# A change to a kernel

A Trainium2 kernel in Tile. Each change is traced through the code before it is run; then its result is given, and at the end why.

## The inputs

From the reference program:

~~~python
D_MODEL = 1024
BATCH = 1
SEQ = 1024
DEPTH = 2
CHUNK = 64
N_EVEN = (DEPTH + 1) // 2
N_ODD = DEPTH // 2
EPS = 1e-6
S5_WIDTH = D_MODEL
S5_GROUP = 16
S5_GROUPS = S5_WIDTH // S5_GROUP
S5_STATE = 64
RET_HEADS = 8
RET_DK = D_MODEL // (2 * RET_HEADS)
RET_DV = D_MODEL // RET_HEADS
RET_QK = RET_HEADS * RET_DK
RET_WIDTH = RET_HEADS * RET_DV
ROPE_BASE = 10000.0
AB_IN = 2 * S5_WIDTH + 2 * RET_QK + 2 * RET_WIDTH
AB_MIX = S5_WIDTH + RET_WIDTH
CONV_WIDTH = D_MODEL
CONV_K = 31
C_IN = 3 * CONV_WIDTH
kernel_name = 'hybrid_s5_retention_conformer_conv'
_drawn_inputs = setup_inputs
def setup_inputs(seed: int = 0) -> dict:
    key = jax.random.key(seed)
    ks = jax.random.split(key, 24)
    f32 = jnp.float32
    nrm = lambda k, shape, s: jax.random.normal(k, shape, f32) * s
    G, N, H = S5_GROUPS, S5_STATE, S5_GROUP
    a_re = -0.5 + nrm(ks[4], (N_EVEN, G, N), 0.01)
    a_im = math.pi * jnp.arange(N, dtype=f32)[None, None, :] + nrm(ks[5], (N_EVEN, G, N), 0.01)
    log_dt = jax.random.uniform(ks[6], (N_EVEN, G), f32, math.log(1e-3), math.log(1e-1))
    return {
        'x': nrm(ks[0], (BATCH, SEQ, D_MODEL), 1.0),
        'norm_g': 1.0 + nrm(ks[1], (DEPTH, D_MODEL), 0.01),
        'final_g': 1.0 + nrm(ks[2], (D_MODEL,), 0.01),
        'w_in_ab': nrm(ks[3], (N_EVEN, D_MODEL, AB_IN), D_MODEL ** -0.5),
        's5_a_re': a_re,
        's5_a_im': a_im,
        's5_log_dt': log_dt,
        's5_b_re': nrm(ks[7], (N_EVEN, G, N, H), (2.0 * H) ** -0.5),
        's5_b_im': nrm(ks[8], (N_EVEN, G, N, H), (2.0 * H) ** -0.5),
        's5_c_re': nrm(ks[9], (N_EVEN, G, H, N), (2.0 * N) ** -0.5),
        's5_c_im': nrm(ks[10], (N_EVEN, G, H, N), (2.0 * N) ** -0.5),
        's5_d': nrm(ks[11], (N_EVEN, S5_WIDTH), 1.0),
        's5_glu_w': nrm(ks[12], (N_EVEN, S5_WIDTH, S5_WIDTH), S5_WIDTH ** -0.5),
        's5_glu_b': nrm(ks[13], (N_EVEN, S5_WIDTH), 0.01),
        'w_out_ab': nrm(ks[14], (N_EVEN, AB_MIX, D_MODEL), AB_MIX ** -0.5),
        'w_in_c': nrm(ks[15], (N_ODD, D_MODEL, C_IN), D_MODEL ** -0.5),
        'conv_w': nrm(ks[16], (N_ODD, CONV_K, CONV_WIDTH), CONV_K ** -0.5),
        'conv_b': nrm(ks[17], (N_ODD, CONV_WIDTH), 0.01),
        'conv_ln_g': 1.0 + nrm(ks[18], (N_ODD, CONV_WIDTH), 0.01),
        'conv_ln_b': nrm(ks[19], (N_ODD, CONV_WIDTH), 0.01),
        'w_out_c': nrm(ks[20], (N_ODD, CONV_WIDTH, D_MODEL), CONV_WIDTH ** -0.5),
    }
def setup_inputs(seed=0):
    import zlib
    import numpy as np
    out = dict(_drawn_inputs(seed))
    spreads = {}
    factors = {'norm_g': 5.542,
     'final_g': 30.85,
     's5_a_re': 64.0,
     's5_a_im': 50.504,
     's5_log_dt': 51.168,
     's5_b_re': 64.0,
     's5_b_im': 64.0,
     's5_c_re': 64.0,
     's5_c_im': 64.0,
     's5_glu_b': 8.0,
     'conv_b': 8.0,
     'conv_ln_g': 49.534,
     'conv_ln_b': 47.93}
    for name, (base, spread) in spreads.items():
        noise = np.random.default_rng([zlib.crc32(name.encode()), seed]).standard_normal(out[name].shape)
        drawn = base * np.exp(spread * noise) if base else spread * noise
        out[name] = __import__('jax').numpy.asarray(drawn.astype(out[name].dtype))
    for name, factor in factors.items():
        out[name] = (out[name] * factor).astype(out[name].dtype)
    return out
~~~

## The kernel

This version passes the check below. Parts that the changes do not touch are left out, as marked.

~~~python
import math
from contextlib import ExitStack
import numpy as np
import concourse.bass as bass
import concourse.tile as tile
from concourse import mybir
from concourse.masks import make_identity
F32 = mybir.dt.float32
F32R = mybir.dt.float32r
I32 = mybir.dt.int32
AF = mybir.ActivationFunctionType
ALU = mybir.AluOpType
PSUM = bass.MemoryType.PSUM
DRAM = bass.MemoryType.DRAM
P = 128
D = 1024
T = 1024
KB = 8
HALF = 512
NH = 8
EPS = 1e-6
CONV_K = 31
MAGIC = 12582912.0
V_NG0, V_NG1, V_FG, V_GLUB, V_CB, V_LNG, V_LNB = range(7)
class Trunk:
    def __init__(self, ctx, tc, A, out, dbg=None):
        self.ctx, self.tc, self.nc, self.A, self.out = ctx, tc, tc.nc, A, out
        self.dbg = dbg or {}
    def pool(self, name, bufs=1, space=None, stack=None):
        kw = {"space": space} if space is not None else {}
        return (stack or self.ctx).enter_context(self.tc.tile_pool(name=name, bufs=bufs, **kw))
    def bank(self, name, aux=True):
        p = self.ps_aux if aux else self.ps_mm
        return p.tile([P, HALF], F32, name=name, tag="aux" if aux else "mm")
    def vec(self, which, kb):
        return self.vecs[:, which * KB + kb: which * KB + kb + 1]
    def plan(self):
        A = self.A
        seq = [(A["w_ab"][nb], f"u{nb}") for nb in range(8)]
        seq += [(A["w_ab"][nb], f"g{nb}") for nb in range(8, 24)]
        for p in range(4):
            seq += [(A["w_ab"][28 + p], f"k{p}"), (A["w_ab"][24 + p], f"q{p}")]
            seq += [(A["w_v"][2 * p + i], f"v{p}_{i}") for i in range(2)]
        seq += [(A["w_glu"][nb], f"glu{nb}") for nb in range(8)]
        def wo(h):
            return [q for nb in range(8) for q in ((A["w_out"][nb], f"wos{nb}_{h}"),
                                                   (A["w_out"][8 + nb], f"wor{nb}_{h}"))]
        def ab(h):
            return [q for nb in range(8) for q in ((A["w_c"][8 + nb], f"cb{nb}_{h}"),
                                                   (A["w_c"][nb], f"ca{nb}_{h}"))]
        seq += wo(0) + ab(0) + wo(1) + ab(1)
        seq += [(A["w_c"][16 + nb], f"cg{nb}_{h}") for h in range(2) for nb in range(8)]
        seq += [(A["w_out_c"][nb], f"woc{nb}_{h}") for h in range(2) for nb in range(8)]
        self.wseq, self.wissued, self.wgot = seq, {}, 0
    def wnext(self, name, ahead=2):
        assert self.wseq[self.wgot][1] == name, (self.wseq[self.wgot][1], name)
        for i in range(self.wgot, min(self.wgot + ahead + 1, len(self.wseq))):
            if i not in self.wissued:
                self.wissued[i] = self.wload(*self.wseq[i])
        self.wgot += 1
        return self.wissued.pop(self.wgot - 1)
    def wload(self, src, name):
        nc = self.nc
        wf = self.wp.tile([P, D], F32, name=f"wf_{name}", tag="wf", bufs=3)
        nc.sync.dma_start(wf[:], src.rearrange("p k n -> p (k n)"))
        wh = self.wp.tile([P, KB, P], F32R, name=f"wh_{name}", tag="wh", bufs=3)
        wl = self.wp.tile([P, KB, P], F32R, name=f"wl_{name}", tag="wl", bufs=3)
        fl = "p k n -> p (k n)"
        nc.scalar.copy(wh[:].rearrange(fl), wf[:])
        nc.gpsimd.tensor_tensor(wl[:].rearrange(fl), wf[:], wh[:].rearrange(fl).bitcast(F32),
                                op=ALU.subtract)
        return wh, wl
    def mm3(self, ps, w, kb, x, start, stop):
        nc = self.nc
        wh, wl = w
        xh, xl = x
        nc.tensor.matmul(ps, wh[:, kb, :], xh, start=start, stop=False)
        nc.tensor.matmul(ps, wh[:, kb, :], xl, start=False, stop=False)
        nc.tensor.matmul(ps, wl[:, kb, :], xh, start=False, stop=stop)
    def gemm(self, ps, w, xs):
        for kb in range(KB):
            self.mm3(ps, w, kb, (xs[kb][0][:], xs[kb][1][:]), kb == 0, kb == KB - 1)
    def op_tile(self, pool, tag, name):
        return pool.tile([P, HALF], F32R, name=name, tag=tag)
    def run(self):
        tc, nc, A = self.tc, self.nc, self.A
        self.ps_mm = self.pool("ps_mm", 3, PSUM)
        self.cp = self.pool("cp")
        self.wp = self.pool("wp")
        self.opA = self.pool("opA", 16)
        self.dram = self.pool("dram", 1, DRAM)
        self.vecs = self.cp.tile([P, 7 * KB], F32, name="vecs")
        nc.sync.dma_start(self.vecs[:], A["vecs"])
        self.ident = self.cp.tile([P, P], F32, name="ident")
        make_identity(nc, self.ident)
        self.ones = self.cp.tile([P, P], F32, name="ones")
        nc.vector.memset(self.ones[:], 1.0)
        self.epst = self.cp.tile([P, 1], F32, name="epst")
        nc.vector.memset(self.epst[:], EPS)
        dt = lambda n, shape: self.dram.tile(shape, F32, name=n)
# ... lines 101 to 117 left out
    def layer0_front(self, st):
        tc, nc, A = self.tc, self.nc, self.A
# ... lines 120 to 122 left out
        ev = self.pool("ev", 1, stack=early)
# ... lines 124 to 127 left out
        acc = ev.tile([P, T], F32, name="sqacc")
        for kb in range(KB):
            xt = ev.tile([P, T], F32, name=f"x_{kb}", tag="xin", bufs=2)
            nc.sync.dma_start(xt[:], A["xT"][kb])
            g = self.vec(V_NG0, kb)
            sq = acc if kb == 0 else ev.tile([P, T], F32, name=f"sq_{kb}", tag="sq", bufs=2)
# ... lines 134 to 146 left out
        self.R = self.mid.tile([P, T], F32, name="R0")
        for h in range(2):
            c = slice(h * HALF, (h + 1) * HALF)
            self.rstd(self.R[:, c], [acc[:, c]], ev, f"r0_{h}")
        rt = self.bank("rt_ps")
        for b in range(8):
            nc.tensor.matmul(rt[:, b:b + 1], acc[:, b * P:(b + 1) * P], self.ones[:, 0:1],
                             start=True, stop=True)
        self.Rtok = self.cp.tile([P, 8], F32, name="Rtok")
        rs = ev.tile([P, 8], F32, name="rts")
        nc.scalar.activation(rs[:], rt[:, :8], AF.Sqrt, scale=1.0 / D, bias=self.epst[:])
        nc.vector.reciprocal(self.Rtok[:], rs[:])
        self.s5_params(sp, ev)
        early.close()
        self.s5 = self.pool("s5w", 1, stack=st)
        def scaled(nb, w, name, cb):
            for h in range(2):
                ps = self.bank(f"mm_{name}_{h}", aux=False)
                self.gemm(ps[:], w, xs[h])
                cb(h, ps)
        def u_block(nb, w):
            ut = uv.tile([P, 8, P], F32, name=f"ut_{nb}", tag="ut", bufs=2)
            def evac(h, ps):
                r = self.R[:, h * HALF:(h + 1) * HALF]
                nc.vector.tensor_tensor(ut[:, :, h * 64:(h + 1) * 64],
                                        ps[:].rearrange("p (m j) -> p j m", j=8),
                                        r.rearrange("p (m j) -> p j m", j=8), op=ALU.mult)
            scaled(nb, w, f"u{nb}", evac)
            nc.sync.dma_start(self.u_d[nb * P:(nb + 1) * P], ut[:])
        def gate_block(nb, w, dst):
            gt = uv.tile([P, T], F32, name=f"gt_{nb}", tag="ut", bufs=2)
            def evac(h, ps):
                c = slice(h * HALF, (h + 1) * HALF)
                nc.vector.tensor_tensor(gt[:, c], ps[:], self.R[:, c], op=ALU.mult)
                nc.scalar.activation(gt[:, c], gt[:, c], AF.Silu)
            scaled(nb, w, f"g{nb}", evac)
            k = nb % 8
            nc.sync.dma_start(dst[k * P:(k + 1) * P], gt[:])
        for nb in range(8):
            u_block(nb, self.wnext(f"u{nb}"))
        for nb in range(8, 24):
            if nb % 2 == 0:
                self.s5_batch((nb - 8) // 2)
            gate_block(nb, self.wnext(f"g{nb}"), self.gs_d if nb < 16 else self.gr_d)
    def rstd(self, dst, parts, pool, name, eps=True):
        nc = self.nc
        ps = self.bank(f"{name}_ps")
        n = len(parts)
        for i, a in enumerate(parts):
            nc.tensor.matmul(ps[:], self.ones[:], a, start=i == 0, stop=i == n - 1)
        s = pool.tile([P, HALF], F32, name=f"{name}_s", tag="rstd_s", bufs=1)
        nc.scalar.activation(s[:], ps[:], AF.Sqrt, scale=1.0 / D, bias=self.epst[:])
        nc.vector.reciprocal(dst, s[:])
    def s5_params(self, sp, tp):
        nc, A = self.nc, self.A
        v = nc.vector
        n_ = [0]
        NP = 32
        def t(shape=(NP,), dt=F32, keep=None):
            n_[0] += 1
            if keep:
                return sp.tile([P, *shape], dt, name=keep)
            return tp.tile([P, *shape], dt, name=f"s5t{n_[0]}", tag=f"s5t_{'x'.join(map(str, shape))}_{dt}",
                           bufs=8)
        def ts(o, a, s1, op0, s2=None, op1=None):
            if s2 is None:
                v.tensor_scalar(o[:], a, s1, None, op0=op0)
            else:
                v.tensor_scalar(o[:], a, s1, s2, op0=op0, op1=op1)
            return o
        def tt(o, a, b, op, eng=v):
            eng.tensor_tensor(o, a, b, op=op)
        def load(name, shape, pool=sp):
            q = pool.tile([P, *shape], F32, name=f"s5_{name}")
            nc.sync.dma_start(q[:], A[name])
            return q
        prm = load("s5_prm", (3, NP))
        are, aim, ldt = prm[:, 0, :], prm[:, 1, :], prm[:, 2, :]
        br, bi = load("s5_br", (NP, 16), tp), load("s5_bi", (NP, 16), tp)
        self.cr, self.nci = load("s5_cr", (NP, 16)), load("s5_ci", (NP, 16))
        self.cbr, self.cbni = load("s5_cbr", (NP, 32)), load("s5_cbi", (NP, 32))
        self.shm = load("s5_shift", (8, P))
        self.m01 = load("s5_m01", (P,))
        v.tensor_scalar(self.nci[:], self.nci[:], -1.0, None, op0=ALU.mult)
        v.tensor_scalar(self.cbni[:], self.cbni[:], -1.0, None, op0=ALU.mult)
        def expf(x_ap, keep=None):
            x = t()
            ts(x, x_ap, -87.33, ALU.max, 88.37, ALU.min)
# ... lines 235 to 252 left out
        live = t()
# ... lines 254 to 277 left out
        cq = t((2, NP))
        ts(cq, aq[:], -1.0, ALU.mult, 1.0, ALU.add)
        ts(aq, aq[:], -1.0, ALU.mult, 2.0, ALU.add)
        sq = t((2, NP))
# ... lines 282 to 302 left out
        def cmul(orr, oi, ar, ai, brr, bii, shape, eng=v):
            t1, t2, t3, t4 = t(shape), t(shape), t(shape), t(shape)
            tt(t1[:], ar, brr, ALU.mult, eng)
            tt(t2[:], ai, bii, ALU.mult, eng)
            tt(t3[:], ar, bii, ALU.mult, eng)
            tt(t4[:], ai, brr, ALU.mult, eng)
            tt(orr, t1[:], t2[:], ALU.subtract, eng)
            tt(oi, t3[:], t4[:], ALU.add, eng)
# ... lines 311 to 351 left out
        x1 = [tp.tile([P, NP, 16], F32, name=f"s5bb{i}", tag="s5bb", bufs=4) for i in range(4)]
        gp = nc.gpsimd
# ... lines 354 to 366 left out
        def grow(er, ei, top):
            n = 1
            while n < top:
                m = min(n, top - n)
                b2 = lambda q: q[:, n, :].unsqueeze(1).broadcast_to([P, m, NP])
                cmul(er[:, n + 1:n + m + 1, :], ei[:, n + 1:n + m + 1, :], er[:, 1:m + 1, :],
                     ei[:, 1:m + 1, :], b2(er), b2(ei), (m, NP))
                n += m
# ... lines 375 to 378 left out
        self.e1 = (e1r, e1i)
        self.e2 = (e2r, e2i)
    def s5_batch(self, B):
        nc, w = self.nc, self.s5
        gp, v = nc.gpsimd, nc.vector
        q0 = 4 * B
        qs = slice(q0, q0 + 4)
        def big(name, tag, bufs, dt=F32):
            return w.tile([P, 4, P], dt, name=f"{name}_{B}", tag=tag, bufs=bufs)
        def outer(o_r, o_i, ar, ai, br, bi, view, eng, sub_i=False):
            tg = "tmpP" if eng is gp else "tmpV"
            f = lambda t: view(t[:])
            t1, t2 = big("t1" + tg, tg, 4), big("t2" + tg, tg, 4)
            eng.tensor_tensor(f(t1), ar, br, op=ALU.mult)
            eng.tensor_tensor(f(t2), ai, bi, op=ALU.mult)
            eng.tensor_tensor(o_r[:], t1[:], t2[:], op=ALU.subtract)
            t3, t4 = big("t3" + tg, tg, 4), big("t4" + tg, tg, 4)
            eng.tensor_tensor(f(t3), ar, bi, op=ALU.mult)
            eng.tensor_tensor(f(t4), ai, br, op=ALU.mult)
            eng.tensor_tensor(o_i[:], t3[:], t4[:], op=ALU.add)
        U = w.tile([P, 8, P], F32, name=f"U_{B}", tag="U", bufs=2)
# ... lines 400 to 430 left out
        V = []
# ... lines 432 to 457 left out
        gp.tensor_tensor(c1(t1), c0(zz[0]), c0(Tc), op=ALU.mult)
        gp.tensor_tensor(c1(t2), c0(zz[1]), c0(Ts), op=ALU.mult)
        t3, t4 = big("d3", "tmpP", 4), big("d4", "tmpP", 4)
        gp.tensor_tensor(c1(t3), c0(zz[0]), c0(Ts), op=ALU.mult)
        gp.tensor_tensor(c1(t4), c0(zz[1]), c0(Tc), op=ALU.mult)
# ... lines 463 to 471 left out
        Kt = w.tile([P, P], F32, name=f"Kt_{B}", tag="Kt", bufs=1)
        dd = w.tile([P, P], F32, name=f"dd_{B}", tag="dd", bufs=2)
        nc.sync.dma_start(dd[:], self.A["s5_dd"][:, B, :])
        v.tensor_tensor(Kt[:], kp[:, :P], dd[:], op=ALU.add)
        W1 = w.tile([P, P, 8], F32, name=f"W1_{B}", tag="W1", bufs=1)
# ... lines 477 to 482 left out
        yb = w.tile([P, 4, 2, P], F32, name=f"yb_{B}", tag="yb", bufs=1)
# ... lines 484 to 496 left out
    def y_pass(self, rp, cb):
        nc = self.nc
        rows = slice(cb * P, (cb + 1) * P)
        yt = rp.tile([P, 8, P], F32, name=f"yp_{cb}", tag="yp", bufs=1)
        nc.sync.dma_start(yt[:], self.y_d[rows])
        yn = rp.tile([P, P, 8], F32, name=f"yn_{cb}", tag="ynt", bufs=1)
# ... lines 503 to 505 left out
        gt = rp.tile([P, T], F32, name=f"gsl_{cb}", tag="gsl", bufs=1)
# ... lines 507 to 509 left out
    def retention(self, st):
        nc, A = self.nc, self.A
        rp = self.pool("ret", 1, stack=st)
        self.rp = rp
        self.rk = rp.tile([P, 2, T], F32, name="ropek")
        nc.sync.dma_start(self.rk[:], A["rope_k"])
        self.mask = rp.tile([P, NH, P], F32, name="retmask")
        nc.sync.dma_start(self.mask[:], A["ret_mask"])
        self.kdec = rp.tile([P, NH, 64], F32, name="kdec")
        nc.sync.dma_start(self.kdec[:], A["ret_kdec"])
        self.g128 = rp.tile([P, 4], F32, name="g128")
# ... lines 521 to 527 left out
    def ret_proj(self, pair):
        nc, A, rp = self.nc, self.A, self.rp
        rq = rp.tile([P, 2, T], F32, name=f"ropeq_{pair}", tag="ropeq", bufs=1)
        nc.sync.dma_start(rq[:], A["rope_q"][pair])
        res = []
        for nm, nb, tab in (("k", 28 + pair, self.rk), ("q", 24 + pair, rq)):
            w = self.wnext(f"{nm}{pair}")
            raw = rp.tile([P, T], F32, name=f"{nm}raw_{pair}", tag="raw", bufs=2)
            swp = rp.tile([P, T], F32, name=f"{nm}swp_{pair}", tag="swp", bufs=1)
            o = rp.tile([P, T], F32, name=f"{nm}rot_{pair}", tag=f"{nm}rot", bufs=1)
# ... lines 538 to 552 left out
        vt = rp.tile([P, 8, 256], F32, name=f"v_{pair}", tag="v", bufs=2)
# ... lines 554 to 566 left out
    def ret_heads(self, pair, K, Q, V):
        nc, rp = self.nc, self.rp
        v = nc.vector
        kt = rp.tile([P, 8, P], F32, name=f"kt_{pair}", tag="kt", bufs=1)
# ... lines 571 to 578 left out
        S = rp.tile([P, 8, P], F32, name=f"S_{pair}", tag="S", bufs=1)
# ... lines 580 to 599 left out
        sc = [rp.tile([P, 8, P], F32, name=f"sc{hh}_{pair}", tag=f"sc{hh}", bufs=1) for hh in range(2)]
# ... lines 601 to 610 left out
        for hh in range(2):
            h = 2 * pair + hh
            r = slice(64 * hh, 64 * hh + 64)
            gt = rp.tile([P, T], F32, name=f"grl_{h}", tag="grl", bufs=2)
            nc.sync.dma_start(gt[:], self.gr_d[h * P:(h + 1) * P])
            for hf in range(2):
# ... lines 617 to 623 left out
                st6 = rp.tile([P, 4, 6], F32, name=f"st_{h}_{hf}", tag="bst", bufs=2)
                mv = rp.tile([P, 4, 2], F32, name=f"mv_{h}_{hf}", tag="bmv", bufs=2)
# ... lines 626 to 628 left out
                sd = rp.tile([P, 4], F32, name=f"sd_{h}_{hf}", tag="bsd", bufs=2)
                nc.scalar.activation(sd[:], mv[:, :, 1], AF.Sqrt, bias=self.epst[:])
                rs = rp.tile([P, 4], F32, name=f"rs_{h}_{hf}", tag="brs", bufs=2)
                v.reciprocal(rs[:], sd[:])
                on = rp.tile([P, 4, P], F32, name=f"on_{h}_{hf}", tag="on", bufs=2)
                for b4 in range(4):
                    v.tensor_scalar(on[:, b4, :], ps[:, b4 * P:(b4 + 1) * P], mv[:, b4, 0:1], rs[:, b4:b4 + 1],
                                    op0=ALU.subtract, op1=ALU.mult)
                tp = self.bank(f"rt{hf}_{h}")
                for b4 in range(4):
                    nc.tensor.transpose(tp[:, b4 * P:(b4 + 1) * P], on[:, b4, :], self.ident[:])
                c = slice(hf * HALF, (hf + 1) * HALF)
                v.tensor_tensor(gt[:, c], tp[:], gt[:, c], op=ALU.mult)
            nc.sync.dma_start(self.yr_d[h * P:(h + 1) * P], gt[:])
    def split(self, src, hi, lo, eng):
        self.nc.scalar.copy(hi[:], src)
        eng.tensor_tensor(lo[:], src, hi[:].bitcast(F32), op=ALU.subtract)
    def layer0_back_and_layer1(self, st):
        nc, A = self.nc, self.A
        v, gp = nc.vector, nc.gpsimd
        opB = self.pool("opB", 16, stack=st)
        lp = self.pool("l1", 1, stack=st)
        self.ps_aux = self.pool("ps_aux1", 2, PSUM, stack=st)
        ps_cv = self.pool("ps_cv", 3, PSUM, stack=st)
        hs = lambda h: slice(h * HALF, (h + 1) * HALF)
        rows = lambda k: slice(k * P, (k + 1) * P)
        def load_split(src, name):
            res = [[], []]
            for kb in range(KB):
                f = self.wp.tile([P, T], F32, name=f"{name}f{kb}", tag="wf", bufs=3)
                nc.sync.dma_start(f[:], src[rows(kb)])
                for h in range(2):
                    a, b = (self.op_tile(self.opA, f"A{h}", f"{name}{q}{kb}_{h}") for q in "hl")
                    self.split(f[:, hs(h)], a, b, v)
                    res[h].append((a, b))
            return res
        ys_in = load_split(self.yn_d, "y")
        ys = [[None] * KB for _ in range(2)]
        for nb in range(8):
            w = self.wnext(f"glu{nb}")
            for h in range(2):
                yg = lp.tile([P, HALF], F32, name=f"yg{nb}_{h}", tag="ld", bufs=3)
                nc.sync.dma_start(yg[:], self.yg_d[rows(nb), hs(h)])
                ps = self.bank(f"mm_glu{nb}_{h}", aux=False)
                self.gemm(ps[:], w, ys_in[h])
                sg = lp.tile([P, HALF], F32, name=f"sg{nb}_{h}", tag="ev", bufs=3)
                nc.scalar.activation(sg[:], ps[:], AF.Sigmoid, bias=self.vec(V_GLUB, nb))
                v.tensor_tensor(sg[:], sg[:], yg[:], op=ALU.mult)
                a, b = (self.op_tile(opB, f"B{h}", f"ys{q}{nb}_{h}") for q in "hl")
                self.split(sg[:], a, b, v)
                ys[h][nb] = (a, b)
        yr = load_split(self.yr_d, "yr")
        hx = [None, None]
        def w_out(h):
            acc = lp.tile([P, HALF], F32, name=f"sa_{h}", tag="sacc", bufs=1)
            for nb in range(8):
                xt = lp.tile([P, HALF], F32, name=f"xr{nb}_{h}", tag="ld", bufs=3)
                nc.sync.dma_start(xt[:], A["xT"][nb, :, hs(h)])
                ws = self.wnext(f"wos{nb}_{h}")
                wr = self.wnext(f"wor{nb}_{h}")
                ps = self.bank(f"mm_wo{nb}_{h}", aux=False)
                seq = [(ws, ys[h], kb) for kb in range(KB)] + [(wr, yr[h], kb) for kb in range(KB)]
                if nb == 0:
                    seq.append(seq.pop(KB - 1))
                for i, (w, x, kb) in enumerate(seq):
                    self.mm3(ps[:], w, kb, (x[kb][0][:], x[kb][1][:]), i == 0, i == 2 * KB - 1)
                t = lp.tile([P, HALF], F32, name=f"x1_{nb}_{h}", tag="ev", bufs=3)
                v.tensor_tensor(t[:], ps[:], xt[:], op=ALU.add)
                nc.sync.dma_start(self.x1_d[rows(nb), hs(h)], t[:])
                if nb == 0:
                    nc.scalar.activation(acc[:], t[:], AF.Square)
                else:
                    sq = lp.tile([P, HALF], F32, name=f"x1q{nb}_{h}", tag="ev", bufs=3)
                    nc.scalar.activation(sq[:], t[:], AF.Square)
                    gp.tensor_tensor(acc[:], acc[:], sq[:], op=ALU.add)
            R = lp.tile([P, HALF], F32, name=f"R1_{h}", tag="R1", bufs=1)
            self.rstd(R[:], [acc[:]], lp, f"r1_{h}")
            res = []
            for kb in range(KB):
                t = lp.tile([P, HALF], F32, name=f"x1n{kb}_{h}", tag="ld", bufs=3)
                nc.sync.dma_start(t[:], self.x1_d[rows(kb), hs(h)])
                gp.tensor_tensor(t[:], t[:], R[:], op=ALU.mult)
                a, b = (self.op_tile(self.opA, f"A{h}", f"h1{q}{kb}_{h}") for q in "hl")
                g = self.vec(V_NG1, kb)
                nc.scalar.mul(a[:], t[:], g)
                v.scalar_tensor_tensor(b[:], t[:], g, a[:].bitcast(F32), op0=ALU.mult, op1=ALU.subtract)
                res.append((a, b))
            hx[h] = res
        PADW = CONV_K - 1
        ub = [[None] * 8 for _ in range(2)]
        tail = lp.tile([P, 8, PADW], F32, name="utail")
        def ab(h):
            for nb in range(8):
                wb = self.wnext(f"cb{nb}_{h}")
                pb = self.bank(f"mm_b{nb}_{h}", aux=False)
                self.gemm(pb[:], wb, hx[h])
                sg = lp.tile([P, HALF], F32, name=f"sb{nb}_{h}", tag="ev", bufs=3)
                nc.scalar.activation(sg[:], pb[:], AF.Sigmoid)
                wa = self.wnext(f"ca{nb}_{h}")
                pa = self.bank(f"mm_a{nb}_{h}", aux=False)
                self.gemm(pa[:], wa, hx[h])
                u = lp.tile([P, PADW + HALF], F32, name=f"u{nb}_{h}", tag="u", bufs=5)
                if h == 0:
                    gp.memset(u[:, :PADW], 0.0)
                else:
                    nc.scalar.copy(u[:, :PADW], tail[:, nb, :])
                v.tensor_tensor(u[:, PADW:], pa[:], sg[:], op=ALU.mult)
                if h == 0:
                    nc.scalar.copy(tail[:, nb, :], u[:, HALF:])
                ub[h][nb] = u
        def gates(h):
            for nb in range(8):
                wg = self.wnext(f"cg{nb}_{h}")
                pg = self.bank(f"mm_g{nb}_{h}", aux=False)
                self.gemm(pg[:], wg, hx[h])
                sg = lp.tile([P, HALF], F32, name=f"sgg{nb}_{h}", tag="ev", bufs=3)
                nc.scalar.activation(sg[:], pg[:], AF.Silu)
                nc.sync.dma_start(self.gs_d[rows(nb), hs(h)], sg[:])
        cw = lp.tile([P, 8, CONV_K], F32, name="convw")
        nc.sync.dma_start(cw[:], A["conv_w"])
        cv = [[None] * 8 for _ in range(2)]
        zs = [[None] * 8 for _ in range(2)]
        def conv(h):
            for n2 in range(0, 8, 2):
                accs, outs = [], []
                for nb in (n2, n2 + 1):
                    acc = ps_cv.tile([P, HALF], F32, name=f"cv{nb}_{h}", tag="cv")
                    nc.scalar.activation(acc[:], ub[h][nb][:, 0:HALF], AF.Identity, scale=cw[:, nb, 0:1],
                                         bias=self.vec(V_CB, nb))
                    accs.append(acc)
                    outs.append(opB.tile([P, HALF], F32, name=f"co{nb}_{h}", tag="B0"))
                for k in range(1, CONV_K):
                    for i, nb in enumerate((n2, n2 + 1)):
                        dst = outs[i] if k == CONV_K - 1 else accs[i]
                        v.scalar_tensor_tensor(dst[:], ub[h][nb][:, k:k + HALF], cw[:, nb, k:k + 1], accs[i][:],
                                               op0=ALU.mult, op1=ALU.add)
                cv[h][n2:n2 + 2] = outs
        def conv_norm(h):
            sm = lp.tile([P, HALF], F32, name=f"cs_{h}", tag="cs", bufs=1)
            gp.tensor_tensor(sm[:], cv[h][0][:], cv[h][1][:], op=ALU.add)
            for nb in range(2, 8):
                gp.tensor_tensor(sm[:], sm[:], cv[h][nb][:], op=ALU.add)
            mp = self.bank(f"cm_{h}")
            nc.tensor.matmul(mp[:], self.ones[:], sm[:], start=True, stop=True)
            mean = lp.tile([P, HALF], F32, name=f"mean_{h}", tag="cs2", bufs=1)
            nc.scalar.mul(mean[:], mp[:], 1.0 / D)
            acc = lp.tile([P, HALF], F32, name=f"cq_{h}", tag="cs", bufs=1)
            for nb in range(8):
                c = cv[h][nb]
                gp.tensor_tensor(c[:], c[:], mean[:], op=ALU.subtract)
                if nb == 0:
                    nc.scalar.activation(acc[:], c[:], AF.Square)
                else:
                    sq = lp.tile([P, HALF], F32, name=f"cvq{nb}_{h}", tag="ev", bufs=3)
                    nc.scalar.activation(sq[:], c[:], AF.Square)
                    gp.tensor_tensor(acc[:], acc[:], sq[:], op=ALU.add)
            R = lp.tile([P, HALF], F32, name=f"RL_{h}", tag="cs2", bufs=1)
            self.rstd(R[:], [acc[:]], lp, f"rl_{h}")
            for nb in range(8):
                c = cv[h][nb]
                gp.tensor_tensor(c[:], c[:], R[:], op=ALU.mult)
                nc.scalar.activation(c[:], c[:], AF.Silu, scale=self.vec(V_LNG, nb), bias=self.vec(V_LNB, nb))
                g = lp.tile([P, HALF], F32, name=f"gl{nb}_{h}", tag="ld", bufs=3)
                nc.sync.dma_start(g[:], self.gs_d[rows(nb), hs(h)])
                gp.tensor_tensor(g[:], g[:], c[:], op=ALU.mult)
                a, b = (self.op_tile(opB, f"B{1 - h}", f"z{q}{nb}_{h}") for q in "hl")
                self.split(g[:], a, b, gp)
                zs[h][nb] = (a, b)
        def w_out_c(h):
            acc = lp.tile([P, HALF], F32, name=f"fa_{h}", tag="sacc", bufs=1)
            x2 = []
            for nb in range(8):
                w = self.wnext(f"woc{nb}_{h}")
                xt = lp.tile([P, HALF], F32, name=f"x1l{nb}_{h}", tag="ld", bufs=3)
                nc.sync.dma_start(xt[:], self.x1_d[rows(nb), hs(h)])
                ps = self.bank(f"mm_oc{nb}_{h}", aux=False)
                self.gemm(ps[:], w, zs[h])
                t = self.opA.tile([P, HALF], F32, name=f"x2_{nb}_{h}", tag=f"A{h}")
                v.tensor_tensor(t[:], ps[:], xt[:], op=ALU.add)
                if nb == 0:
                    nc.scalar.activation(acc[:], t[:], AF.Square)
                else:
                    sq = lp.tile([P, HALF], F32, name=f"x2q{nb}_{h}", tag="ev", bufs=3)
                    nc.scalar.activation(sq[:], t[:], AF.Square)
                    gp.tensor_tensor(acc[:], acc[:], sq[:], op=ALU.add)
                x2.append(t)
            R = lp.tile([P, HALF], F32, name=f"RF_{h}", tag="R1", bufs=1)
            self.rstd(R[:], [acc[:]], lp, f"rf_{h}")
            for nb in range(8):
                t = x2[nb]
                v.scalar_tensor_tensor(t[:], t[:], self.vec(V_FG, nb), R[:], op0=ALU.mult, op1=ALU.mult)
                nc.sync.dma_start(self.out[rows(nb), hs(h)], t[:])
        w_out(0)
        ab(0)
        w_out(1)
        ab(1)
        gates(0)
        gates(1)
        conv(0)
        conv_norm(0)
        w_out_c(0)
        conv(1)
        conv_norm(1)
        w_out_c(1)
def _blocks(w):
    n = w.shape[1] // P
    return np.ascontiguousarray(w.reshape(KB, P, n, P).transpose(2, 1, 0, 3))
def _shape_constants():
    f = np.float32
    c = {}
    half = 32
    freqs = (f(10000.0) ** (-np.arange(half, dtype=f) / f(half))).astype(f)
    ang = (np.arange(T, dtype=f)[None, :] * freqs[:, None]).astype(f).astype(np.float64)
    cos, sin = np.cos(ang), np.sin(ang)
    rope = np.stack([np.concatenate([cos, cos] * 2, 0), np.concatenate([-sin, sin] * 2, 0)], 1)
    c["rope_k"] = rope.astype(f)
    gam = 1.0 - 2.0 ** (-5.0 - np.arange(NH, dtype=np.float64))
    i = np.arange(P, dtype=np.float64)
    qd = 0.125 * gam[:, None] ** ((np.arange(T) % P)[None, :] + 1.0)
    qdec = np.repeat(qd.reshape(4, 2, 1, T), 64, axis=2).reshape(4, P, 1, T)
    c["rope_q"] = (rope[None] * qdec).astype(f)
    jj, ii = np.meshgrid(i, i, indexing="ij")
    ok = ~((ii < 64) & (jj >= 64))
    m = np.where(ok[:, None, :], gam[None, :, None] ** (np.abs(ii - jj) - (ii + 1.0))[:, None, :], 0.0)
    c["ret_mask"] = m.astype(f)
    c["ret_kdec"] = np.repeat((gam[None, :] ** (127.0 - i)[:, None])[:, :, None], 64, axis=2).astype(f)
    c["ret_g128"] = np.repeat((gam ** 128.0).reshape(4, 2).T, 64, axis=0).astype(f)
    sh = np.zeros((16, 8, 8, 16, 8), f)
# ... lines 857 to 860 left out
    c["s5_shift"] = sh.reshape(P, 8, P)
    m01 = np.ones((P, P), f)
    m01[:, 0] = 0.0
    c["s5_m01"] = m01
    return {k: np.ascontiguousarray(v) for k, v in c.items()}
def layout(inp):
    inp = {k: np.asarray(v) for k, v in inp.items()}
    f = np.float32
    A = {}
    A["xT"] = inp["x"][0].T.reshape(KB, P, T)
    w = inp["w_in_ab"][0]
    order = np.concatenate([w[:, 0:2048], w[:, 4096:5120], w[:, 2048:3072]], axis=1)
    A["w_ab"] = _blocks(order)
    wv = w[:, 3072:4096].reshape(2, 4, P, 4, 256)
    A["w_v"] = wv.transpose(3, 0, 2, 1, 4).reshape(8, P, KB, P)
    A["w_glu"] = _blocks(inp["s5_glu_w"][0])
    wo = inp["w_out_ab"][0]
    A["w_out"] = np.concatenate([_blocks(wo[:1024]), _blocks(wo[1024:])], 0)
    A["w_c"] = _blocks(inp["w_in_c"][0])
# ... lines 880 to 904 left out
    return {k: np.ascontiguousarray(v, dtype=f) for k, v in A.items()}
def body(tc, A, out, dbg=None):
    with ExitStack() as ctx:
        Trunk(ctx, tc, A, out, dbg).run()
def kernel(**inputs):
    import concourse.bacc as bacc
    from concourse.bass_utils import run_bass_kernel_spmd
    arrays = layout(inputs)
    nc = bacc.Bacc("TRN2", target_bir_lowering=False, num_devices=1)
    A = {k: nc.dram_tensor(k, v.shape, F32, kind="ExternalInput").ap() for k, v in arrays.items()}
    out = nc.dram_tensor("outT", (D, T), F32, kind="ExternalOutput").ap()
    with tile.TileContext(nc) as tc:
        body(tc, A, out)
    r = run_bass_kernel_spmd(nc, [arrays], core_ids=[0])
    return np.ascontiguousarray(r.results[0]["outT"].T)[None]
~~~

## The check

Each version is built for the chip and then run in the instruction-level simulator with its race detector on. The run must end, and the outputs must be finite and agree with the reference within bounds. A version can fail by a data race, a semaphore race, a deadlock, NaN or inf, wrong values, a read of memory that it has not written, or a refusal by the build. The simulator fills memory that was never written with NaN and refuses most reads of bytes that still belong to an earlier tile. Tile gives a tile its slot at its first write; tiles of one tag take their slots in the order in which the code first writes them, while other ready work may be reordered; a deadlock over slots is found when the kernel is built.

## Change 1, to the kernel above

~~~diff
--- before.py
+++ after.py
@@ -1,5 +1,5 @@
 import math
-from contextlib import ExitStack
+from contextlib import ExitStack, contextmanager
 import numpy as np
 import concourse.bass as bass
 import concourse.tile as tile
@@ -23,6 +23,7 @@
 MAGIC = 12582912.0
 V_NG0, V_NG1, V_FG, V_GLUB, V_CB, V_LNG, V_LNB = range(7)
 class Trunk:
+    TAPS = 4
     def __init__(self, ctx, tc, A, out, dbg=None):
         self.ctx, self.tc, self.nc, self.A, self.out = ctx, tc, tc.nc, A, out
         self.dbg = dbg or {}
@@ -48,8 +49,10 @@
         def ab(h):
             return [q for nb in range(8) for q in ((A["w_c"][8 + nb], f"cb{nb}_{h}"),
                                                    (A["w_c"][nb], f"ca{nb}_{h}"))]
-        seq += wo(0) + ab(0) + wo(1) + ab(1)
-        seq += [(A["w_c"][16 + nb], f"cg{nb}_{h}") for h in range(2) for nb in range(8)]
+        def cg(h, nbs):
+            return [(A["w_c"][16 + nb], f"cg{nb}_{h}") for nb in nbs]
+        seq += wo(0) + wo(1)[:2] + ab(0) + wo(1)[2:] + cg(0, range(2)) + ab(1) + cg(0, range(2, 8))
+        seq += cg(1, range(8))
         seq += [(A["w_out_c"][nb], f"woc{nb}_{h}") for h in range(2) for nb in range(8)]
         self.wseq, self.wissued, self.wgot = seq, {}, 0
     def wnext(self, name, ahead=2):
@@ -188,13 +191,33 @@
             if nb % 2 == 0:
                 self.s5_batch((nb - 8) // 2)
             gate_block(nb, self.wnext(f"g{nb}"), self.gs_d if nb < 16 else self.gr_d)
+    def square_sum(self, pool, t, nb, h, key, accs):
+        nc = self.nc
+        sq = pool.tile([P, HALF], F32, name=f"{key}q{nb}_{h}", tag="sacc" if nb == 0 else "ev",
+                       bufs=1 if nb == 0 else 3)
+        nc.scalar.activation(sq[:], t[:], AF.Square)
+        if nb == 0:
+            accs[(key, h)] = [sq[:]]
+        elif nb < KB - 1:
+            a = accs[(key, h)][0]
+            nc.gpsimd.tensor_tensor(a, a, sq[:], op=ALU.add)
+        else:
+            accs[(key, h)].append(sq[:])
+    def at(self, priority):
+        @contextmanager
+        def cm():
+            old = self.tc.cur_priority
+            self.tc.cur_priority = priority
+            yield
+            self.tc.cur_priority = old
+        return cm()
     def rstd(self, dst, parts, pool, name, eps=True):
         nc = self.nc
         ps = self.bank(f"{name}_ps")
         n = len(parts)
         for i, a in enumerate(parts):
             nc.tensor.matmul(ps[:], self.ones[:], a, start=i == 0, stop=i == n - 1)
-        s = pool.tile([P, HALF], F32, name=f"{name}_s", tag="rstd_s", bufs=1)
+        s = pool.tile([P, HALF], F32, name=f"{name}_s", tag="ev", bufs=3)
         nc.scalar.activation(s[:], ps[:], AF.Sqrt, scale=1.0 / D, bias=self.epst[:])
         nc.vector.reciprocal(dst, s[:])
     def s5_params(self, sp, tp):
@@ -667,7 +690,7 @@
         for nb in range(8):
             w = self.wnext(f"glu{nb}")
             for h in range(2):
-                yg = lp.tile([P, HALF], F32, name=f"yg{nb}_{h}", tag="ld", bufs=3)
+                yg = lp.tile([P, HALF], F32, name=f"yg{nb}_{h}", tag="ld", bufs=2)
                 nc.sync.dma_start(yg[:], self.yg_d[rows(nb), hs(h)])
                 ps = self.bank(f"mm_glu{nb}_{h}", aux=False)
                 self.gemm(ps[:], w, ys_in[h])
@@ -679,10 +702,10 @@
                 ys[h][nb] = (a, b)
         yr = load_split(self.yr_d, "yr")
         hx = [None, None]
-        def w_out(h):
-            acc = lp.tile([P, HALF], F32, name=f"sa_{h}", tag="sacc", bufs=1)
-            for nb in range(8):
-                xt = lp.tile([P, HALF], F32, name=f"xr{nb}_{h}", tag="ld", bufs=3)
+        accs = {}
+        def w_out(h, nbs):
+            for nb in nbs:
+                xt = lp.tile([P, HALF], F32, name=f"xr{nb}_{h}", tag="ld", bufs=2)
                 nc.sync.dma_start(xt[:], A["xT"][nb, :, hs(h)])
                 ws = self.wnext(f"wos{nb}_{h}")
                 wr = self.wnext(f"wor{nb}_{h}")
@@ -695,19 +718,15 @@
                 t = lp.tile([P, HALF], F32, name=f"x1_{nb}_{h}", tag="ev", bufs=3)
                 v.tensor_tensor(t[:], ps[:], xt[:], op=ALU.add)
                 nc.sync.dma_start(self.x1_d[rows(nb), hs(h)], t[:])
-                if nb == 0:
-                    nc.scalar.activation(acc[:], t[:], AF.Square)
-                else:
-                    sq = lp.tile([P, HALF], F32, name=f"x1q{nb}_{h}", tag="ev", bufs=3)
-                    nc.scalar.activation(sq[:], t[:], AF.Square)
-                    gp.tensor_tensor(acc[:], acc[:], sq[:], op=ALU.add)
+                self.square_sum(lp, t, nb, h, "s1", accs)
+        def h1(h):
             R = lp.tile([P, HALF], F32, name=f"R1_{h}", tag="R1", bufs=1)
-            self.rstd(R[:], [acc[:]], lp, f"r1_{h}")
+            self.rstd(R[:], accs[("s1", h)], lp, f"r1_{h}")
             res = []
             for kb in range(KB):
-                t = lp.tile([P, HALF], F32, name=f"x1n{kb}_{h}", tag="ld", bufs=3)
+                t = lp.tile([P, HALF], F32, name=f"x1n{kb}_{h}", tag="ld", bufs=2)
                 nc.sync.dma_start(t[:], self.x1_d[rows(kb), hs(h)])
-                gp.tensor_tensor(t[:], t[:], R[:], op=ALU.mult)
+                (gp if kb % 2 else v).tensor_tensor(t[:], t[:], R[:], op=ALU.mult)
                 a, b = (self.op_tile(self.opA, f"A{h}", f"h1{q}{kb}_{h}") for q in "hl")
                 g = self.vec(V_NG1, kb)
                 nc.scalar.mul(a[:], t[:], g)
@@ -736,8 +755,8 @@
                 if h == 0:
                     nc.scalar.copy(tail[:, nb, :], u[:, HALF:])
                 ub[h][nb] = u
-        def gates(h):
-            for nb in range(8):
+        def gates(h, nbs):
+            for nb in nbs:
                 wg = self.wnext(f"cg{nb}_{h}")
                 pg = self.bank(f"mm_g{nb}_{h}", aux=False)
                 self.gemm(pg[:], wg, hx[h])
@@ -748,88 +767,140 @@
         nc.sync.dma_start(cw[:], A["conv_w"])
         cv = [[None] * 8 for _ in range(2)]
         zs = [[None] * 8 for _ in range(2)]
-        def conv(h):
-            for n2 in range(0, 8, 2):
-                accs, outs = [], []
-                for nb in (n2, n2 + 1):
-                    acc = ps_cv.tile([P, HALF], F32, name=f"cv{nb}_{h}", tag="cv")
-                    nc.scalar.activation(acc[:], ub[h][nb][:, 0:HALF], AF.Identity, scale=cw[:, nb, 0:1],
-                                         bias=self.vec(V_CB, nb))
-                    accs.append(acc)
-                    outs.append(opB.tile([P, HALF], F32, name=f"co{nb}_{h}", tag="B0"))
-                for k in range(1, CONV_K):
-                    for i, nb in enumerate((n2, n2 + 1)):
-                        dst = outs[i] if k == CONV_K - 1 else accs[i]
-                        v.scalar_tensor_tensor(dst[:], ub[h][nb][:, k:k + HALF], cw[:, nb, k:k + 1], accs[i][:],
-                                               op0=ALU.mult, op1=ALU.add)
-                cv[h][n2:n2 + 2] = outs
-        def conv_norm(h):
+        NT = self.TAPS
+        pilot = [None, None]
+        def conv(h, n2):
+            accs_, outs, us, first = [], [], [], []
+            for nb in (n2, n2 + 1):
+                u = ub[h][nb]
+                s0 = lp.tile([P, HALF], F32, name=f"tp{nb}_{h}_0", tag="tp", bufs=3)
+                nc.scalar.activation(s0[:], u[:, 0:HALF], AF.Identity, scale=cw[:, nb, 0:1],
+                                     bias=self.vec(V_CB, nb))
+                for k in range(1, NT):
+                    sk = lp.tile([P, HALF], F32, name=f"tp{nb}_{h}_{k}", tag="tp", bufs=3)
+                    nc.scalar.mul(sk[:], u[:, k:k + HALF], cw[:, nb, k:k + 1])
+                    gp.tensor_tensor(s0[:], s0[:], sk[:], op=ALU.add)
+                first.append(s0)
+                us.append(u)
+                accs_.append(ps_cv.tile([P, HALF], F32, name=f"cv{nb}_{h}", tag="cv"))
+                outs.append(opB.tile([P, HALF], F32, name=f"co{nb}_{h}", tag="B0"))
+            for k in range(NT, CONV_K):
+                for i, nb in enumerate((n2, n2 + 1)):
+                    src = first[i] if k == NT else accs_[i]
+                    dst = outs[i] if k == CONV_K - 1 else accs_[i]
+                    if k == CONV_K - 1 and n2 == 6:
+                        v.tensor_tensor(accs_[i][:], accs_[i][:], pilot[h][:], op=ALU.subtract)
+                    v.scalar_tensor_tensor(dst[:], us[i][:, k:k + HALF], cw[:, nb, k:k + 1], src[:],
+                                           op0=ALU.mult, op1=ALU.add)
+            cv[h][n2:n2 + 2] = outs
+        def conv_pilot(h):
             sm = lp.tile([P, HALF], F32, name=f"cs_{h}", tag="cs", bufs=1)
             gp.tensor_tensor(sm[:], cv[h][0][:], cv[h][1][:], op=ALU.add)
-            for nb in range(2, 8):
+            for nb in range(2, 6):
                 gp.tensor_tensor(sm[:], sm[:], cv[h][nb][:], op=ALU.add)
             mp = self.bank(f"cm_{h}")
             nc.tensor.matmul(mp[:], self.ones[:], sm[:], start=True, stop=True)
-            mean = lp.tile([P, HALF], F32, name=f"mean_{h}", tag="cs2", bufs=1)
-            nc.scalar.mul(mean[:], mp[:], 1.0 / D)
-            acc = lp.tile([P, HALF], F32, name=f"cq_{h}", tag="cs", bufs=1)
-            for nb in range(8):
+            pl = lp.tile([P, HALF], F32, name=f"pilot_{h}", tag="pilot", bufs=1)
+            nc.scalar.mul(pl[:], mp[:], 1.0 / (6 * P))
+            pilot[h] = pl
+        def conv_center(h):
+            acc = lp.tile([P, HALF], F32, name=f"cq_{h}", tag="cq", bufs=1)
+            for nb in range(6):
                 c = cv[h][nb]
-                gp.tensor_tensor(c[:], c[:], mean[:], op=ALU.subtract)
+                gp.tensor_tensor(c[:], c[:], pilot[h][:], op=ALU.subtract)
                 if nb == 0:
                     nc.scalar.activation(acc[:], c[:], AF.Square)
                 else:
                     sq = lp.tile([P, HALF], F32, name=f"cvq{nb}_{h}", tag="ev", bufs=3)
                     nc.scalar.activation(sq[:], c[:], AF.Square)
                     gp.tensor_tensor(acc[:], acc[:], sq[:], op=ALU.add)
-            R = lp.tile([P, HALF], F32, name=f"RL_{h}", tag="cs2", bufs=1)
-            self.rstd(R[:], [acc[:]], lp, f"rl_{h}")
+            accs[("cq", h)] = acc
+        def conv_norm(h):
+            c6, c7 = cv[h][6], cv[h][7]
+            p1 = self.bank(f"cd_{h}")
+            p2 = self.bank(f"cv2_{h}")
+            nc.tensor.matmul(p2[:], self.ones[:], accs[("cq", h)][:], start=True, stop=False)
+            sqs = []
+            for c in (c6, c7):
+                sq = lp.tile([P, HALF], F32, name=f"cvr_{h}_{len(sqs)}", tag="ev", bufs=3)
+                nc.scalar.activation(sq[:], c[:], AF.Square)
+                sqs.append(sq)
+            for i in range(2):
+                nc.tensor.matmul(p1[:], self.ones[:], (c6, c7)[i][:], start=i == 0, stop=i == 1)
+                nc.tensor.matmul(p2[:], self.ones[:], sqs[i][:], start=False, stop=i == 1)
+            dl = lp.tile([P, HALF], F32, name=f"dl_{h}", tag="cs", bufs=1)
+            nc.scalar.mul(dl[:], p1[:], 1.0 / D)
+            vr = lp.tile([P, HALF], F32, name=f"vr_{h}", tag="pilot", bufs=1)
+            nc.scalar.activation(vr[:], p1[:], AF.Square, scale=1.0 / D)
+            v.scalar_tensor_tensor(vr[:], p2[:], 1.0 / D, vr[:], op0=ALU.mult, op1=ALU.subtract)
+            nc.scalar.activation(vr[:], vr[:], AF.Sqrt, bias=self.epst[:])
+            R = lp.tile([P, HALF], F32, name=f"RL_{h}", tag="cq", bufs=1)
+            v.reciprocal(R[:], vr[:])
+            v.tensor_tensor(dl[:], dl[:], R[:], op=ALU.mult)
+            e1, e2, e3, e4 = (gp, gp, gp, gp) if h == 0 else (v, gp, gp, v)
             for nb in range(8):
                 c = cv[h][nb]
-                gp.tensor_tensor(c[:], c[:], R[:], op=ALU.mult)
+                if h == 1 and nb == 0:
+                    e2 = e3 = v
+                elif h == 1:
+                    e2 = e3 = gp
+                e1.tensor_tensor(c[:], c[:], R[:], op=ALU.mult)
+                e2.tensor_tensor(c[:], c[:], dl[:], op=ALU.subtract)
                 nc.scalar.activation(c[:], c[:], AF.Silu, scale=self.vec(V_LNG, nb), bias=self.vec(V_LNB, nb))
-                g = lp.tile([P, HALF], F32, name=f"gl{nb}_{h}", tag="ld", bufs=3)
+                g = lp.tile([P, HALF], F32, name=f"gl{nb}_{h}", tag="ld", bufs=2)
                 nc.sync.dma_start(g[:], self.gs_d[rows(nb), hs(h)])
-                gp.tensor_tensor(g[:], g[:], c[:], op=ALU.mult)
-                a, b = (self.op_tile(opB, f"B{1 - h}", f"z{q}{nb}_{h}") for q in "hl")
-                self.split(g[:], a, b, gp)
+                e3.tensor_tensor(c[:], g[:], c[:], op=ALU.mult)
+                pt = (self.opA, "A1") if h and nb == 7 else (opB, f"B{1 - h}")
+                a, b = (self.op_tile(*pt, f"z{q}{nb}_{h}") for q in "hl")
+                self.split(c[:], a, b, e4)
                 zs[h][nb] = (a, b)
         def w_out_c(h):
-            acc = lp.tile([P, HALF], F32, name=f"fa_{h}", tag="sacc", bufs=1)
             x2 = []
             for nb in range(8):
                 w = self.wnext(f"woc{nb}_{h}")
-                xt = lp.tile([P, HALF], F32, name=f"x1l{nb}_{h}", tag="ld", bufs=3)
+                xt = lp.tile([P, HALF], F32, name=f"x1l{nb}_{h}", tag="ld", bufs=2)
                 nc.sync.dma_start(xt[:], self.x1_d[rows(nb), hs(h)])
                 ps = self.bank(f"mm_oc{nb}_{h}", aux=False)
                 self.gemm(ps[:], w, zs[h])
                 t = self.opA.tile([P, HALF], F32, name=f"x2_{nb}_{h}", tag=f"A{h}")
                 v.tensor_tensor(t[:], ps[:], xt[:], op=ALU.add)
-                if nb == 0:
-                    nc.scalar.activation(acc[:], t[:], AF.Square)
-                else:
-                    sq = lp.tile([P, HALF], F32, name=f"x2q{nb}_{h}", tag="ev", bufs=3)
-                    nc.scalar.activation(sq[:], t[:], AF.Square)
-                    gp.tensor_tensor(acc[:], acc[:], sq[:], op=ALU.add)
+                self.square_sum(lp, t, nb, h, "s2", accs)
+                nc.scalar.mul(t[:], t[:], self.vec(V_FG, nb))
                 x2.append(t)
             R = lp.tile([P, HALF], F32, name=f"RF_{h}", tag="R1", bufs=1)
-            self.rstd(R[:], [acc[:]], lp, f"rf_{h}")
+            self.rstd(R[:], accs[("s2", h)], lp, f"rf_{h}")
             for nb in range(8):
                 t = x2[nb]
-                v.scalar_tensor_tensor(t[:], t[:], self.vec(V_FG, nb), R[:], op0=ALU.mult, op1=ALU.mult)
+                (gp if nb % 3 == 2 else v).tensor_tensor(t[:], t[:], R[:], op=ALU.mult)
                 nc.sync.dma_start(self.out[rows(nb), hs(h)], t[:])
-        w_out(0)
-        ab(0)
-        w_out(1)
-        ab(1)
-        gates(0)
-        gates(1)
-        conv(0)
-        conv_norm(0)
-        w_out_c(0)
-        conv(1)
-        conv_norm(1)
-        w_out_c(1)
+        with self.at(100000):
+            w_out(0, range(8))
+            h1(0)
+        with self.at(200000):
+            w_out(1, range(1))
+            with self.at(110000):
+                ab(0)
+            w_out(1, range(1, 8))
+            h1(1)
+        with self.at(300000):
+            gates(0, range(2))
+            with self.at(210000):
+                ab(1)
+            gates(0, range(2, 8))
+            gates(1, range(8))
+        for h in range(2):
+            for n2 in range(0, 8, 2):
+                with self.at(800000 + 10000 * h + 1000 * n2):
+                    if n2 == 6:
+                        with self.at(150000 + h):
+                            conv_pilot(h)
+                    conv(h, n2)
+            with self.at(160000 + h):
+                conv_center(h)
+            with self.at(170000 + h):
+                conv_norm(h)
+            with self.at(400000 + 10000 * h):
+                w_out_c(h)
 def _blocks(w):
     n = w.shape[1] // P
     return np.ascontiguousarray(w.reshape(KB, P, n, P).transpose(2, 1, 0, 3))
~~~

### Trace

1. The diff, hunk by hunk.
 - Import of `contextmanager`; class constant `TAPS = 4`.
 - `plan`: weight order becomes `wo(0) + wo(1)[:2] + ab(0) + wo(1)[2:] + cg(0, range(2)) + ab(1) + cg(0, range(2, 8))`, then `cg(1, ...)`.
 - `square_sum`: first square in tag `sacc`, the others in `ev`, block 7 kept apart. `at`: sets `tc.cur_priority`. `rstd`: scratch moves from `rstd_s` (1) to `ev` (3).
 - `ld` drops from 3 to 2 slots; `w_out` is cut into `w_out(h, nbs)` and `h1(h)`; `gates` takes `nbs`.
 - `conv(h, n2)`: four taps on ScalarE and GpSimd in tag `tp` (3), the rest on VectorE in PSUM; blocks 6 and 7 get a pilot subtracted.
 - `conv_pilot`, `conv_center`, `conv_norm`: tags `cs`, `pilot`, `cq`, `ev`; two aux banks.
 - z of block 7, half 1, goes to `opA` tag `A1`; the split reads `c`, not `g`.
 - `w_out_c`: the final gain is applied early. The driver nests priorities.

2. Weight order. The calls run `w_out(0, range(8))`, `w_out(1, range(1))`, `ab(0)`, `w_out(1, range(1, 8))`, `gates(0, range(2))`, `ab(1)`, `gates(0, range(2, 8))`, `gates(1, ...)`. `wo(1)[:2]` is wos0_1 and wor0_1, exactly the first call's pair. `wo(1)[2:]` starts at wos1_1. The assertion in `wnext` holds at every trip.

3. `square_sum`. nb=0: square into `sacc`, list `[sq[:]]`. nb=1..6: added in place on GpSimd, SBUF only. nb=7: appended. `rstd` runs n=2: matmul 0 with start, matmul 1 with stop, so the total is all eight squares. Is `sacc` reused too soon? s1_1 is first written in `w_out(1, range(1))`, traced after `h1(0)` whose matmul reads s1_0; the next is s2_0, after `h1(1)`. Block 7's `ev` tile stays live across one further `ev` tile, the `rstd` scratch; three slots serve.

4. The `tp` tag. For a pair: s0a is held, its three sk pass through the other slots, then s0b is held and its three sk pass through the last slot. Each sk is freed by the GpSimd add; s0a and s0b by the k=4 VectorE operation, which needs only a `cv` bank. There are three `cv` banks and two are used per pair. No loop.

5. Does `u` with 5 slots close a cycle? u5_0 waits for a tile of `conv(0, 0)`, later in the code. That needs u0_0, u1_0, `tp`, `cv` and a B0 slot, free once `w_out(0)` has read ys[0]. u6_0 and u7_0 wait for nothing past `conv(0, 2)`, which needs u2 and u3.
 With six tiles released by `conv(0, 0..4)`, indices 0..10 exist, so u3_1 (index 11) needs `conv(0, 6)`. That needs `pilot[0]`, thus aux bank cm_0, which follows r1_1 in tag order. r1_1 belongs to `h1(1)`, traced before `ab(1)`, and depends on `w_out(1)`, not on any later u. Its `ev` tiles follow sb7_0, which needs only `conv(0, 2)`.
 Last: u7_1 (index 15) needs 11 releases: eight of half 0, two of `conv(1, 0)`, one of `conv(1, 2)`, which reads u2_1 and u3_1. `conv(1, 6)` is not needed. No cycle.

6. One-slot tags. `cs`: cs_0, dl_0, cs_1, dl_1. `pilot`: pilot_0, vr_0, pilot_1, vr_1. `cq`: cq_0, RL_0, cq_1, RL_1. vr_0 waits for `conv(0, 6)` and `conv_center(0)` to read pilot_0; neither needs vr_0. RL_0 waits for p2's first matmul. `conv(1, 6)` needs cs_1, hence the end of `conv_norm(0)`, which depends on nothing of half 1's convolution except gates and `w_out(1)`. cm_1 follows rf_0, from `w_out_c(0)`, also independent of it.

7. Slots of B0 for half 1. Sixteen slots: eight hold co_1 once co_0 is gone. Each block takes two and releases its `c` only after `self.split(c[:], a, b, e4)`. Free slots before block nb are 8-nb: 8 at nb=0, 4 at nb=4, 2 at nb=6, 1 at nb=7, which would stall for ever. `pt = (self.opA, "A1") if h and nb == 7` closes that. A1 then holds h1_1, released after `gates(1)`; the two z tiles come before the eight x2_1, and 2+8 fit in 16. Half 0 uses B1, freed by `w_out(1)`, with 16 slots for 16 tiles.

8. Values of the norm. pilot is the mean over 768 channels, so the centred first six blocks sum to about zero, and p1 over blocks 6 and 7 divided by 1024 is the remaining mean d. Their pilot is subtracted at k=30, from `accs_`, before the last tap. vr = p2/1024 - d², p2 holding cq plus both squares. The result is c·R - d·R, which equals the old normalisation apart from rounding. `AF.Sqrt` adds EPS through the bias, as before.

9. Operands and banks. In `v.tensor_tensor(accs_[i][:], accs_[i][:], pilot[h][:], ...)` and in the vr line, one input is PSUM and one SBUF; the Trainium skill allows one PSUM tensor input per VectorE instruction. GpSimd gets only SBUF tiles. p1 and p2 are separate tiles, hence separate banks, so interleaved groups do not clear each other's bits. PSUM totals 3+2+3=8 banks.

10. Space in layer 1, bytes per partition. cp about 1312 printed; wp 9·4096=36864; opA and opB 65536 each. `l1`: ld 4096, ev 6144, sacc, R1, cs, pilot, cq 10240, tp 6144, u 5·2176=10880, utail 960, convw 992: 39456. Sum 208704, against about 208 KiB (the skill's usable size). Before it was 204608. Whether `mid` with its 4096-byte R0 is still open lies in left-out lines of `run`; even then 212800 fits narrowly. The front pool `ev` grows by 4096 through the new scratch tag; its total cannot be formed.

11. Does the in-place work race? `c` is scaled by R after its square and matmuls read it; Tile tracks each of these accesses, and x1_d and gs_d accesses likewise. Priorities alter scheduling, not the recorded dependencies.

12. Weighing: the riskiest new place is the B0 count at half 1, block 7, closed by the move to `A1`; next the space, which the printed sums leave within the limit. The forecast is that the version passes, with residual doubt on space in left-out pools.

Verdict before the run: it passes the check (chance of passing: 82 in 100).

### Result

The version passed the check.

## Why change 1 passed

A near version deadlocked:

~~~text
DeadlockException: Deadlock detected!
Tile wh_woc3_1_10497 (needed by I-10499, InstTensorCopy from kernel.py::72) is waiting for a slot of tag 'wh' of pool 'wp' (bufs=3); all of that tag's slots are held by wh_woc0_1_9904, wh_woc1_1_9943, wh_woc2_1_10459.
Tile wf_woc6_1_10612 (needed by I-10613, InstDMACopy from kernel.py::68) is waiting for a slot of tag 'wf' of pool 'wp' (bufs=3); all of that tag's slots are held by wf_woc3_1_10495, wf_woc4_1_10534, wf_woc5_1_10573.
Tile x1l2_1_10540 (needed by I-10541, InstDMACopy from kernel.py::861) is waiting for a slot of tag 'ld' of pool 'l1' (bufs=2); all of that tag's slots are held by x1l0_1_10463, x1l1_1_10501.
[cut]
~~~

From that version to this one:

~~~diff
--- before.py
+++ after.py
@@ -851,5 +851,6 @@
                 nc.sync.dma_start(g[:], self.gs_d[rows(nb), hs(h)])
                 e3.tensor_tensor(c[:], g[:], c[:], op=ALU.mult)
-                a, b = (self.op_tile(opB, f"B{1 - h}", f"z{q}{nb}_{h}") for q in "hl")
+                pt = (self.opA, "A1") if h and nb == 7 else (opB, f"B{1 - h}")
+                a, b = (self.op_tile(*pt, f"z{q}{nb}_{h}") for q in "hl")
                 self.split(c[:], a, b, e4)
                 zs[h][nb] = (a, b)
~~~

Half 1 most easily breaks on tag `B0`. Its 16 slots hold eight `co` tiles. Each block of `conv_norm(1)` takes two slots for its z pair and gives back one, its `c`, only once `self.split(c[:], a, b, e4)` has read it. Before block nb, 8 - nb slots are free: two at block 6, one at block 7. The line `pt = (self.opA, "A1") if h and nb == 7 else (opB, f"B{1 - h}")` sends the last pair to `A1`, where `h1_1` is released after `gates(1)` and 2 + 8 tiles fit in 16.

The near version lacks that line. Its hi tile for block 7 takes the last slot: 14 z, one hi and `c` make 16. The lo tile waits for `c`, whose last read is the subtract that writes lo. Every `gemm` of `w_out_c(1)` reads all eight z pairs, so none is freed. The message shows the queue behind this: `wh_woc0_1_9904`, `wh_woc1_1_9943` and `wh_woc2_1_10459` held, and `x1l0_1_10463`, `x1l1_1_10501` never released. The `B0` wait itself is likely in the cut lines. That a slot frees only after its tile's last access is how Tile releases tiles; the check's statement gives only the first write and the order. Nothing reaches a chip.

The trace in hindsight. The forecast was right. Step 7 decided it: the counts 8, 4, 2, 1 and the exit through `A1` recount correctly, and the near version's run confirms the stall. Step 6 is false in "depends on nothing of half 1's convolution except gates and w_out(1)": the `ev` tiles of `conv_center(0)` and `conv_norm(0)` follow `sb5_1`, `sb6_1` and `sb7_1`, which fill all three slots until `u5_1` is written, and that needs a release from `conv(1, 0)`. Its "also independent of it" for `rf_0` is false for the same reason. Even `u7_1` needs no more than `conv(1, 0)` and a release from `conv(1, 2)`, and those two need no `pilot_1`, so no cycle forms. Step 3 is false, without harm, in saying that block 7's `ev` tile stays live across the `rstd` scratch: the scratch is first written by the `AF.Sqrt` activation on `ps`, after the matmul that reads block 7's tile for the last time. Step 10's sums, 208704, 204608 and 212800, recount correctly; its question about `mid`, and about the front pool, rested on left-out lines. The pass settles both space doubts for the build.

To carry over. When a loop writes two new tiles per trip into a tag whose old tiles it frees one per trip, count the free slots at the last trip, where the pair must fit before its source is released.
